# A change to a kernel

A Trainium2 kernel in Tile. Each change is traced through the code before it is run; then its result is given, and at the end why.

## The inputs

From the reference program:

~~~python
D_MODEL = 2048
BATCH = 1
SEQ = 512
DEPTH = 2
DEC_BATCH = 8
DEC_SEQ = 1
PAST_LEN = 2048
PAGE_SIZE = 128
ATT_WIDTH = D_MODEL // 2
RWKV_WIDTH = D_MODEL - ATT_WIDTH
HEAD_DIM = 64
N_Q_HEADS = ATT_WIDTH // HEAD_DIM
N_KV_HEADS = 4
GQA_GROUP = N_Q_HEADS // N_KV_HEADS
KV_WIDTH = N_KV_HEADS * HEAD_DIM
WINDOW = 128
BLOCK = WINDOW
ROT_DIM = HEAD_DIM // 4
ROPE_THETA = 500000.0
RW_HEAD = 64
RW_HEADS = RWKV_WIDTH // RW_HEAD
DECAY_LORA = 64
ICLR_LORA = 64
NORM_EPS = 1e-5
GN_EPS = 64e-5
NEG_BIG = -1e30
Q_OFF = 0
KA_OFF = Q_OFF + ATT_WIDTH
VA_OFF = KA_OFF + KV_WIDTH
R_OFF = VA_OFF + KV_WIDTH
KR_OFF = R_OFF + RWKV_WIDTH
VR_OFF = KR_OFF + RWKV_WIDTH
WD_OFF = VR_OFF + RWKV_WIDTH
AD_OFF = WD_OFF + DECAY_LORA
GA_OFF = AD_OFF + ICLR_LORA
GR_OFF = GA_OFF + ATT_WIDTH
IN_WIDTH = GR_OFF + RWKV_WIDTH
SHIFT_DIM = GA_OFF - R_OFF
kernel_name = "hymba_swa_sink_rwkv7_adaln_step"
_drawn_inputs = setup_inputs
def setup_inputs(seed: int = 0) -> dict:
    key = jax.random.key(seed)
    ks = jax.random.split(key, 25)
    f32 = jnp.float32
    def nrm(k, shape, s):
        return jax.random.normal(k, shape, f32) * s
    return {
        "x_prompt": nrm(ks[0], (BATCH, SEQ, D_MODEL), 1.0),
        "x_sample": nrm(ks[1], (DEC_BATCH, DEC_SEQ, D_MODEL), 1.0),
        "cache_k": nrm(ks[2], (DEPTH, DEC_BATCH, WINDOW, N_KV_HEADS, HEAD_DIM), 1.0),
        "cache_v": nrm(ks[3], (DEPTH, DEC_BATCH, WINDOW, N_KV_HEADS, HEAD_DIM), 1.0),
        "state_wkv": nrm(ks[4], (DEPTH, DEC_BATCH, RW_HEADS, RW_HEAD, RW_HEAD), 1.0),
        "state_shift": nrm(ks[5], (DEPTH, DEC_BATCH, SHIFT_DIM), 1.0),
        "c_prompt": nrm(ks[6], (BATCH, D_MODEL), 1.0),
        "c_sample": nrm(ks[7], (DEC_BATCH, D_MODEL), 1.0),
        "norm_g": 1.0 + nrm(ks[8], (DEPTH, D_MODEL), 0.01),
        "w_ada": nrm(ks[9], (DEPTH, D_MODEL, 3 * D_MODEL), 0.5 * D_MODEL ** -0.5),
        "b_ada": nrm(ks[10], (DEPTH, 3 * D_MODEL), 0.01),
        "w_in": nrm(ks[11], (DEPTH, D_MODEL, IN_WIDTH), D_MODEL ** -0.5),
        "mu_shift": jax.random.uniform(ks[12], (DEPTH, SHIFT_DIM), f32),
        "w0": nrm(ks[13], (DEPTH, RWKV_WIDTH), 0.5),
        "w_decay": nrm(ks[14], (DEPTH, DECAY_LORA, RWKV_WIDTH), 0.1),
        "a0": nrm(ks[15], (DEPTH, RWKV_WIDTH), 0.1),
        "w_iclr": nrm(ks[16], (DEPTH, ICLR_LORA, RWKV_WIDTH), 0.1),
        "k_k": 1.0 + nrm(ks[17], (DEPTH, RWKV_WIDTH), 0.1),
        "k_a": 1.0 + nrm(ks[18], (DEPTH, RWKV_WIDTH), 0.1),
        "r_k": nrm(ks[19], (DEPTH, RW_HEADS, RW_HEAD), 0.1),
        "ln_w": 1.0 + nrm(ks[20], (DEPTH, RWKV_WIDTH), 0.1),
        "ln_b": nrm(ks[21], (DEPTH, RWKV_WIDTH), 0.01),
        "sinks": nrm(ks[22], (DEPTH, N_Q_HEADS), 0.5),
        "w_out": nrm(ks[23], (DEPTH, D_MODEL, D_MODEL), D_MODEL ** -0.5),
        "final_g": 1.0 + nrm(ks[24], (D_MODEL,), 0.01),
    }
def setup_inputs(seed=0):
    import zlib
    import numpy as np
    out = dict(_drawn_inputs(seed))
    spreads = {}
    factors = {'norm_g': 4.019, 'ln_w': 2.931, 'ln_b': 21.444, 'sinks': 30.631, 'final_g': 31.186}
    for name, (base, spread) in spreads.items():
        noise = np.random.default_rng([zlib.crc32(name.encode()), seed]).standard_normal(out[name].shape)
        drawn = base * np.exp(spread * noise) if base else spread * noise
        out[name] = __import__('jax').numpy.asarray(drawn.astype(out[name].dtype))
    for name, factor in factors.items():
        out[name] = (out[name] * factor).astype(out[name].dtype)
    return out
~~~

## The kernel

This version passes the check below. Parts that the changes do not touch are left out, as marked.

~~~python
from contextlib import ExitStack
import numpy as np
import concourse.bass as bass
import concourse.tile as tile
from concourse import mybir
from concourse._compat import with_exitstack
F32 = mybir.dt.float32
F32R = mybir.dt.float32r
AF = mybir.ActivationFunctionType
ALU = mybir.AluOpType
AX = mybir.AxisListType
PSUM = bass.MemoryType.PSUM
DRAM = bass.MemoryType.DRAM
L = 2
D = 2048
KT = 16
T = 512
B = 8
N = T + B
NH = N // 2
SHT = 25
EPS = 1e-5
GN_EPS = 64e-5
NW2 = 68
RAWS = 4
DEC = float(np.exp(-0.5))
T_LORA = 0
T_R, T_KR, T_VR = 1, 2, 3
T_K = 25
T_V = 27
T_Q = 29
T_GR = 37
T_GA = 45
NT = 53
P_MU = 0
P_KK = 25
P_KA = 33
P_RK = 41
P_W0 = 49
P_A0 = 57
P_LNW = 65
P_LNB = 73
P_NG = 81
P_BADA = 97
P_SINK = 145
P_SINKS = 161
NP = 162
C_ID = 0
C_WM = 128
C_AM = 256
C_SEL = 512
C_ID64 = 640
C_ZM = 704
C_RST = 712
C_RC = C_RST + N
C_RS = C_RC + N
C_IDX = C_RS + N
NC = C_IDX + 256
C_BONES = NC
C_CMAT = NC + 128
C_ROT = NC + 256
KO = [8, 9, 10, 11, 12, 13, 14, 15, 0, 1, 2, 3, 4, 5, 6, 7]
EARLY = 3
RELOAD = 4
QA = 5
QS = [(P, m) for P in range(2) for m in range(4)]
def _order():
    o = [("L",)] + [("P", 0, i) for i in range(3)] + [("R", p) for p in range(4)]
    between = [("R", p) for p in range(4, 8)] + [("A", i) for i in range(EARLY)]
    for p in range(1, 8):
        o += [("P", p, i) for i in range(3)] + [between[p - 1]]
    o += [("K", 0), ("V", 0), ("K", 1), ("V", 1)]
    for i, q in enumerate(QS):
        o.append(("Q",) + q)
        if i == QA:
            o.append(("A", EARLY))
    o += [("A", i) for i in range(EARLY + 1, 8)]
    return o
ORDER = _order()
SIDE = 1
DIST = 8
SEQ = 14
ELT = 4
LOG = 30
INV = 95
DEPTH = 3
RMS = 24
NR = 4
GATEGAP = 48
ADAGAP = 40
ADQ = 3
FIRST = 6
LEAD = 14
LEADGAP = 7
W = [0, 0, 8, 8, 12, 12, 12, 24, 8, 12, 4, 16, 4, 4, 30, 4, 4, 4, 4, 4, 4, 4, 8, 8, 8, 6, 24, 24, 95, 8, 4, 4, 14, 14, 14, 12, 12, 16, 30, 8, 12, 12, 4, 20, 12, 30, 8, 30, 8, 12, 4, 8, 20, 8, 12, 12, 12, 4, 8, 30, 24, 8, 12, 12, 8, 8, 8, 4, 16, 8, 30, 4, 12, 7, 4, 8, 12, 6, 12, 6]
class Side:
    def __init__(self):
        self.active = []
        self.count = 0
        self.last = 0
    def add(self, gen):
        self.active.append([self.count, gen])
        return self.active[-1]
    def run(self, item):
        try:
            w = next(item[1])
        except StopIteration:
            self.active.remove(item)
            return
        item[0] = self.count + (w or DIST)
    def tick(self):
        self.count += 1
        if self.count - self.last < SIDE or not self.active:
            return
        item = min(self.active, key=lambda x: x[0])
        if item[0] <= self.count:
            self.last = self.count
            self.run(item)
    def drain(self, until=None):
        while self.active and not (until and until()):
            item = min(self.active, key=lambda x: x[0])
            self.count = max(self.count, item[0])
            self.run(item)
@with_exitstack
def body(ctx, tc, xt, ct, consts, pars, wada, win, wout, lora, sst, swkv, ck, cv, cvn, fing,
         o_y, o_kp, o_vp, o_sp, o_sh, o_ks, o_vs, o_vn, o_ss):
    nc = tc.nc
    ve, se, ge, pe, sy = nc.vector, nc.scalar, nc.gpsimd, nc.tensor, nc.sync
    cpool = ctx.enter_context(tc.tile_pool(name="const", bufs=1))
    wp = ctx.enter_context(tc.tile_pool(name="wp", bufs=4))
    lay = ctx.enter_context(tc.tile_pool(name="lay", bufs=1))
    wk = ctx.enter_context(tc.tile_pool(name="wk", bufs=1))
    sm = ctx.enter_context(tc.tile_pool(name="sm", bufs=4))
    accp = ctx.enter_context(tc.tile_pool(name="accp", bufs=2, space=PSUM))
    psp = ctx.enter_context(tc.tile_pool(name="psp", bufs=4, space=PSUM))
    dp = ctx.enter_context(tc.tile_pool(name="dp", bufs=2, space=DRAM))
    ctx.enter_context(tc.manual_schedule())
    side = Side()
    def t2(shape, name, dt=F32):
        return wk.tile(shape, dt, tag="t2", name=name, bufs=NW2)
    def ps1(name):
        return psp.tile([128, 512], F32, tag="ps", name=name)
    def v2(ap):
        return ap.rearrange("p (a b) -> p a b", a=2)
    cs = t2([128, KT * 32], "cs")
    sy.dma_start(out=cs.rearrange("p (k r) -> p k r", r=32), in_=ct)
    cst = cpool.tile([128, NC], F32, name="cst")
    par = cpool.tile([128, L, NP], F32, name="par")
    fg = cpool.tile([128, KT], F32, name="fg")
    mats = t2([128, 3, 128], "mats")
    sy.dma_start(out=cst[:, 0:128], in_=consts[:, 0:128])
    sy.dma_start(out=par, in_=pars.rearrange("l p c -> p l c"))
    x0 = []
    for k in range(KT):
        x = t2([128, N], "x")
        sy.dma_start(out=x, in_=xt[:, k])
        x0.append(x)
    xs0 = lay.tile([128, KT, B], F32, tag="xs", name="xs", bufs=1)
    one = cpool.tile([128, 1], F32, name="one")
    ve.memset(one, 1.0)
    ident = cst[:, C_ID:C_ID + 128]
    wmask = cst[:, C_WM:C_WM + 128]
    amask = cst[:, C_AM:C_AM + 256]
    selm = cst[:, C_SEL:C_SEL + 128]
    id64 = cst[:, C_ID64:C_ID64 + 64]
    zmask = cst[:, C_ZM:C_ZM + 8].rearrange("p (a m) -> p a m", a=2)
    rst = cst[:, C_RST:C_RST + N]
    rc = cst[:, C_RC:C_RC + N]
    rs = cst[:, C_RS:C_RS + N]
    idx = cst[:, C_IDX:C_IDX + 256].rearrange("p (j t) -> p j t", j=8)
    cT = cpool.tile([128, KT, 32], F32, name="cT")
    ch = t2([128, KT * 32], "ch")
    se.activation(out=ch, in_=cs, func=AF.Tanh, scale=0.5)
    ve.scalar_tensor_tensor(out=ch, in0=ch, scalar=1.0, in1=cs, op0=ALU.add, op1=ALU.mult)
    ve.tensor_scalar(out=cT, in0=ch.rearrange("p (k r) -> p k r", r=32), scalar1=0.5, scalar2=None,
                     op0=ALU.mult)
    hsel = cpool.tile([128, 2], F32, name="hsel")
    sel = cpool.tile([128, 3, 128], F32R, name="sel")
    bones, cmat, rotm = sel[:, 0], sel[:, 1], sel[:, 2]
    bia = cpool.tile([128, 1], F32, name="bia")
    ve.memset(bia, 64 * GN_EPS)
    mhalf = cpool.tile([128, 8], F32, name="mhalf")
    ve.memset(mhalf, -0.5)
    omu = cpool.tile([128, L, SHT], F32, name="omu")
    hwa = cpool.tile([128, L, 16], F32, name="hwa")
    hka = cpool.tile([128, L, 8], F32, name="hka")
    oka = cpool.tile([128, L, 8], F32, name="oka")
    lnw8 = cpool.tile([128, L, 8], F32, name="lnw8")
    nsk = cpool.tile([128, L, 17], F32, name="nsk")
    def derive():
        ve.tensor_copy(hsel, mats[:, 0, 0:128:64])
        ve.tensor_copy(sel, mats)
        ve.tensor_scalar(out=omu, in0=par[:, :, P_MU:P_MU + SHT], scalar1=-1.0, scalar2=1.0,
                         op0=ALU.mult, op1=ALU.add)
        ve.tensor_scalar(out=hwa, in0=par[:, :, P_W0:P_W0 + 16], scalar1=0.5, scalar2=None, op0=ALU.mult)
        ve.tensor_scalar(out=hka, in0=par[:, :, P_KA:P_KA + 8], scalar1=0.5, scalar2=None, op0=ALU.mult)
        ve.tensor_scalar(out=oka, in0=hka, scalar1=-1.0, scalar2=1.0, op0=ALU.mult, op1=ALU.add)
        ve.tensor_scalar(out=lnw8, in0=par[:, :, P_LNW:P_LNW + 8], scalar1=8.0, scalar2=None, op0=ALU.mult)
        ve.tensor_scalar(out=nsk, in0=par[:, :, P_SINK:P_SINK + 17], scalar1=-1.0, scalar2=None, op0=ALU.mult)
    mbd = [[cpool.tile([128, 128], F32, name=f"mbd{i}{j}") for j in range(2)] for i in range(2)]
    for i in range(2):
        for j in range(2):
            ge.memset(mbd[i][j], 0.0)
    mods = [lay.tile([128, 3, KT, 9], F32, tag="mod", name=f"mod{l}", bufs=2) for l in range(L)]
    x1 = dp.tile([128, KT, N], F32, tag="x1", name="x1", bufs=1)
    yd = dp.tile([L, 128, 8, N], F32, tag="yd", name="yd", bufs=1)
    gd = dp.tile([L, 128, KT, N], F32, tag="gd", name="gd", bufs=1)
    def ada(l, blocks, w, ahead, gap):
        mod = mods[l]
        jobs = [(n, k) for n in blocks for k in range(KT)]
        raws = {}
        def load(i):
            if i < len(jobs):
                n, k = jobs[i]
                raws[i] = [t2([128, 512], "rawa") for _ in range(w // 128)]
                for j, raw in enumerate(raws[i]):
                    c = 4 * w * n + 512 * j
                    sy.dma_start(out=raw, in_=wada[l, k * 128:(k + 1) * 128, c:c + 512])
        for i in range(ahead):
            load(i)
        yield gap
        for i, (n, k) in enumerate(jobs):
            if k == 0:
                ap = ps1("adps")
            raw = raws.pop(i)
            for g in range(4):
                pe.matmul(ap[32 * g:32 * g + 32, 0:w], cT[:, k, :],
                          raw[g] if w == 512 else raw[0][:, 128 * g:128 * g + 128],
                          start=(k == 0), stop=(k == KT - 1))
            load(i + ahead)
            if k < KT - 1:
                yield gap
                continue
            asb = t2([128, 512], "asb")
            se.copy(out=asb[:, 0:w], in_=ap[:, 0:w])
            yield W[2]
            q = n * w // 512
            tp = ps1("adT")
            for j in range(w // 128):
                pe.transpose(tp[:, 128 * j:128 * j + 128], asb[:, 128 * j:128 * j + 128], ident)
            for j in range(w // 128):
                ts = slice(j, 16, 4) if w == 512 else slice(4 * (n % 4), 4 * (n % 4) + 4)
                m = mod[:, q, ts]
                bada = par[:, l, P_BADA + 16 * q:P_BADA + 16 * q + 16]
                ve.tensor_tensor(
                    out=m, in0=tp[:, 128 * j:128 * j + 128].rearrange("p (g r) -> p g r", r=32)[:, :, 0:9],
                    in1=bada[:, ts].unsqueeze(2).to_broadcast([128, 4, 9]), op=ALU.add)
                if q == 1:
                    ve.tensor_scalar(out=m, in0=m, scalar1=1.0, scalar2=None, op0=ALU.add)
                    ve.tensor_tensor(out=m, in0=m, in1=par[:, l, P_NG:P_NG + 16][:, ts].unsqueeze(2)
                                     .to_broadcast([128, 4, 9]), op=ALU.mult)
            yield W[3]
    number = {"L": lambda: T_LORA, "P": lambda p, i: 1 + 3 * p + i, "K": lambda i: T_K + i, "V": lambda i: T_V + i,
              "Q": lambda P, m: T_Q + 4 * P + m, "R": lambda i: T_GR + i, "A": lambda i: T_GA + i}
    tiles = [number[it[0]](*it[1:]) for it in ORDER]
    wsrc = [src for l in range(L) for src in [win[l, t] for t in tiles] + [wout[l, t] for t in range(KT)]]
    wseq = []
    for b, n in ((0, FIRST), (NT + KT, 2)):
        wseq += [(b + i, q) for q in range(4) for i in range(n)]
        wseq += [(b + i, q) for i in range(n, NT + KT) for q in range(4)]
        wseq += [(b + i, q, 1) for i in range(NT + KT - 2, NT + KT) for q in range(4)]
    held = [(NT + KT + i, q) for q in range(2) for i in range(2)]
    raws, his, splits = {}, {}, {}
    def load_w(n):
        if n < len(wseq):
            i, q = wseq[n][:2]
            raws[n] = wp.tile([128, 4, 128], F32, tag="raw", name="raw", bufs=RAWS)
            sy.dma_start(out=raws[n], in_=wsrc[i][:, 4 * q:4 * q + 4, :])
    def head_w(n):
        if n < len(wseq):
            if wseq[n] in held:
                his[n] = t2([128, 512], "whi", F32R).rearrange("p (k c) -> p k c", k=4)
            else:
                his[n] = wp.tile([128, 4, 128], F32R, tag="hi", name="hi", bufs=DEPTH + 1)
            se.copy(out=his[n], in_=raws[n])
    def split_w(n):
        if n < len(wseq):
            hi = his.pop(n)
            head_w(n + 1)
            if wseq[n] in held:
                lo = t2([128, 512], "wlo", F32R).rearrange("p (k c) -> p k c", k=4)
            else:
                lo = wp.tile([128, 4, 128], F32R, tag="lo", name="lo", bufs=DEPTH)
            ve.tensor_tensor(out=lo, in0=raws.pop(n), in1=hi, op=ALU.subtract)
            splits[wseq[n]] = (n, hi, lo)
            load_w(n + RAWS)
    def acc_tile(name):
        return accp.tile([128, 2, 512], F32, tag="acc", name=name)
    def quarter(ps, key, hh, hl, k0=0, k1=KT, halves=(0, 1)):
        n, hi, lo = splits[key]
        for k in range(4 * key[1], 4 * key[1] + 4):
            for j, (a, b) in enumerate(((hi, hh[k]), (hi, hl[k]), (lo, hh[k]))):
                for h in halves:
                    stop = k == k1 - 1 and j == 2
                    pe.matmul(ps[:, h, 0:NH], a[:, k % 4], b[:, h * NH:(h + 1) * NH],
                              start=(k == k0 and j == 0), stop=stop)
                    if not stop:
                        side.tick()
        if key not in held or halves[-1]:
            del splits[key]
        if key not in held or not halves[0]:
            split_w(n + DEPTH)
    def gemm(i, hh, hl, name):
        ps = acc_tile(name)
        for q in range(4):
            quarter(ps, (i, q), hh, hl)
        return ps[:, :, 0:NH]
    def part(i, q, hh, hl, sums):
        ps = acc_tile("psS")
        quarter(ps, (i, q), hh, hl, 4 * q, 4 * q + 4)
        if q == 0:
            sums[i] = t2([128, N], "part")
            se.copy(out=v2(sums[i]), in_=ps[:, :, 0:NH])
        else:
            ve.tensor_tensor(out=v2(sums[i]), in0=v2(sums[i]), in1=ps[:, :, 0:NH], op=ALU.add)
    def high(x):
        a = t2([128, N], "xhi", F32R)
        se.copy(out=a, in_=x)
        return a
    def low(x, a):
        b = t2([128, N], "xlo", F32R)
        ve.tensor_tensor(out=b, in0=x, in1=a, op=ALU.subtract)
        return a, b
    def sums(lhsT, ab, h, name):
        p = ps1(name)
        for i in range(2):
            pe.matmul(p[:, 0:NH], lhsT, ab[i][:, h * NH:(h + 1) * NH], start=(i == 0), stop=(i == 1))
        return p[:, 0:NH]
    def sumsq(k, x, acc):
        sq = t2([128, N], "sq")
        se.activation(out=sq, in_=x, func=AF.Square)
        if k == 0:
            ve.tensor_copy(acc, sq)
        else:
            ve.tensor_tensor(out=acc, in0=acc, in1=sq, op=ALU.add)
    def rms(acc, h, rstd):
        c0 = h * NH
        ps = ps1("rms")
        for n in range(2):
            pe.matmul(ps[:, n:n + 1], acc[:, c0 + 128 * n:c0 + 128 * n + 128], one, start=True, stop=True)
        pe.matmul(ps[0:NR, 2:3], acc[:, c0 + 256:c0 + NH], one, start=True, stop=True)
        v = sm.tile([128, 4], F32, tag="rmsv", name="rmsv", bufs=2)
        ve.memset(v, 1.0)
        ve.tensor_scalar(out=v[:, 0:2], in0=ps[:, 0:2], scalar1=1.0 / D, scalar2=EPS, op0=ALU.mult, op1=ALU.add)
        ve.tensor_scalar(out=v[0:NR, 2:3], in0=ps[0:NR, 2:3], scalar1=1.0 / D, scalar2=EPS, op0=ALU.mult,
                         op1=ALU.add)
        r = sm.tile([128, 4], F32, tag="rmsr", name="rmsr", bufs=2)
        ge.tensor_tensor(out=r[:, 0:3], in0=v[:, 0:3], in1=mhalf[:, 0:3], op=ALU.pow)
        yield RMS
        pb = ps1("rmsb")
        for n in range(2):
            pe.matmul(pb[:, 128 * n:128 * n + 128], r[:, n:n + 1].to_broadcast([128, 128]), ident, start=True,
                      stop=True)
        pe.matmul(pb[:, 256:NH], r[0:NR, 2:3].to_broadcast([NR, 128]), ident[0:NR, 0:NR], start=True, stop=True)
        if h:
            se.copy(out=rstd[:, c0:c0 + NH], in_=pb[:, 0:NH])
        else:
            ve.tensor_copy(rstd[:, c0:c0 + NH], pb[:, 0:NH])
        yield 4
    def norm(l, rstd, xb, xs, ks, hh, hl, done, c0=0, c1=T):
        mod = mods[l]
        sl = slice(ks[0], ks[-1] + 1)
        if c1 == T:
            xk = xs[:, sl]
            ve.tensor_tensor(out=xk, in0=xk, in1=rstd[:, T:N].unsqueeze(1).to_broadcast([128, len(ks), B]),
                             op=ALU.mult)
            ve.tensor_tensor(out=xk, in0=xk, in1=mod[:, 1, sl, 1:9], op=ALU.mult)
            ve.tensor_tensor(out=xk, in0=xk, in1=mod[:, 0, sl, 1:9], op=ALU.add)
        xns = {}
        def scaled(k):
            xns[k] = t2([128, T], "xn")
            ve.scalar_tensor_tensor(out=xns[k][:, c0:c1], in0=xb[k][:, c0:c1], scalar=mod[:, 1, k, 0:1],
                                    in1=rstd[:, c0:c1], op0=ALU.mult, op1=ALU.mult)
        scaled(ks[0])
        for k in ks:
            xn = xns.pop(k)[:, c0:c1]
            if not c0:
                hh.append(t2([128, N], "hh", F32R))
                hl.append(t2([128, N], "hl", F32R))
            a, b = hh[k], hl[k]
            se.activation(out=a[:, c0:c1], in_=xn, func=AF.Identity, bias=mod[:, 0, k, 0:1])
            if c1 == T:
                se.copy(out=a[:, T:N], in_=xs[:, k])
            if k < ks[-1]:
                scaled(k + 1)
            ve.scalar_tensor_tensor(out=b[:, c0:c1], in0=xn, scalar=mod[:, 0, k, 0:1], in1=a[:, c0:c1],
                                    op0=ALU.add, op1=ALU.subtract)
            if c1 == T:
                ve.tensor_tensor(out=b[:, T:N], in0=xs[:, k], in1=a[:, T:N], op=ALU.subtract)
            done.append(k)
            yield W[75]
    def layer(l, hh, hl, xprev, xnext, start, after):
        mod = mods[l]
        base = l * (NT + KT)
        sstl = lay.tile([128, SHT, B], F32, tag="sst", name="sstl", bufs=1)
        sy.dma_start(out=sstl, in_=sst[l])
        stash = lay.tile([128, SHT, 9], F32, tag="stash", name="stash", bufs=1)
        dw = lay.tile([128, N], F32R, tag="dw", name="dw")
        da = lay.tile([128, N], F32R, tag="da", name="da")
        ysa = lay.tile([128, 8, B], F32, tag="ysa", name="ysa")
        gsa = lay.tile([128, 8, B], F32, tag="gsa", name="gsa")
        yb = {}
        yo = {}
        def shifted(ps, j, m):
            prev = t2([128, 528], "prev")
            ve.memset(prev[:, 0:1], 0.0)
            se.copy(out=v2(prev[:, 1:N + 1]), in_=ps)
            ve.tensor_copy(stash[:, j, :], ps[:, 1, NH - 9:NH])
            se.activation(out=v2(m), in_=ps, func=AF.Identity, scale=omu[:, l, j:j + 1])
            yield W[4]
            ve.tensor_copy(prev[:, T:N], sstl[:, j, :])
            ve.scalar_tensor_tensor(out=m, in0=prev[:, 0:N], scalar=par[:, l, P_MU + j:P_MU + j + 1], in1=m,
                                    op0=ALU.mult, op1=ALU.add)
        def lora_in(ps):
            dm = t2([128, N], "dm")
            yield from shifted(ps, 24, dm)
            yield W[5]
            se.activation(out=dm[0:64], in_=dm[0:64], func=AF.Tanh)
            se.copy(out=dw[0:64], in_=dm[0:64])
            se.copy(out=da[64:128], in_=dm[64:128])
            yield W[6]
            ve.tensor_tensor(out=dw[64:128], in0=dm[0:64], in1=dw[0:64], op=ALU.subtract)
            ve.tensor_tensor(out=da[0:64], in0=dm[64:128], in1=da[64:128], op=ALU.subtract)
        def chain(p, lw, r, kr, v):
            pc = lambda c: par[:, l, c + p:c + p + 1]
            yield W[7]
            smp = sm.tile([128, 6, B], F32, tag="smp", name="smp", bufs=3)
            rbd = sm.tile([128, B, 2], F32, tag="rbd", name="rbd", bufs=2)
# ... lines 429 to 465 left out
            pend8 = sm.tile([128, 8], F32, tag="pend", name="pend", bufs=3)
# ... lines 467 to 483 left out
            for i, x in enumerate((r, kk, ka, k, v)):
                ge.tensor_copy(smp[:, i], x[:, T:N])
            yield W[17]
            c64 = lambda ap: ap[:, 0:T].rearrange("p (c t) -> p c t", t=64)
            qk = []
            kb = []
            for g in range(2):
# ... lines 491 to 503 left out
                yield W[21]
            bc = lambda ap: ap.unsqueeze(2).to_broadcast([128, B, 64])
            rkh = high(rk)
            at = [[], []]
            d1 = dp.tile([2, 16, 32, 32], F32, tag="d1", name="d1")
            for g in range(2):
                for h in range(2):
# ... lines 511 to 520 left out
                    for b in range(2):
                        sy.dma_start(out=d1[b, 8 * h + 4 * g:8 * h + 4 * g + 4].rearrange("c s t -> s c t"),
                                     in_=a[64 + 32 * b:96 + 32 * b, :, 64 + 32 * b:96 + 32 * b])
            rks = low(rk, rkh)
            yield W[23]
            b2 = rk
            for h in range(2):
                sl = slice(h * NH, (h + 1) * NH)
                ve.tensor_tensor(out=b2[:, sl], in0=sums(bones, rks, h, "bp"), in1=v[:, sl], op=ALU.mult)
                yield W[24]
            f = wk.tile([128, 32, 32], F32, tag="inv", name="f", bufs=1)
            for j in range(4):
                sy.dma_start(out=f[j:128:4], in_=d1.rearrange("b c s t -> (b c) s t"))
            xi = wk.tile([128, 8, 32], F32, tag="xi", name="xi", bufs=1)
            ge.tensor_copy(xi, idx)
            tmp = wk.tile([128, 8, 31], F32, tag="invt", name="tmp", bufs=1)
            kbt = []
            sv = []
            for s in range(31):
                tv = tmp[:, :, 0:31 - s]
                ge.tensor_tensor(out=tv, in0=f[:, s:s + 1, s + 1:32].to_broadcast([128, 8, 31 - s]),
                                 in1=xi[:, :, s:s + 1].to_broadcast([128, 8, 31 - s]), op=ALU.mult)
                ge.tensor_tensor(out=xi[:, :, s + 1:32], in0=xi[:, :, s + 1:32], in1=tv, op=ALU.add)
                if s in (10, 20):
                    g = s // 10 - 1
# ... lines 546 to 551 left out
                if s == 5:
                    ps = ps1("vsT")
                    pe.transpose(ps[0:B, 0:128], smp[:, 4], ident)
                    vrow = sm.tile([B, 128], F32, tag="vrow", name="vrow", bufs=2)
                    se.copy(out=vrow, in_=ps[0:B, 0:128])
                    d3 = dp.tile([B, 128], F32, tag="d3", name="d3")
                    sy.dma_start(out=d3, in_=vrow)
                if s in (15, 25):
                    g = (s - 5) // 10 - 1
                    ps = ps1("vT").rearrange("p (x t) -> p x t", t=128)
                    for e in range(4):
                        c = 4 * g + e
                        pe.transpose(ps[0:64, e, :], v[:, 64 * c:64 * c + 64], ident)
                    b = t2([128, 4, 128], "sv")
                    se.copy(out=b[0:64], in_=ps[0:64])
                    sv.append(b)
                yield W[25] if s < 20 else W[74]
            yield W[26]
            d2 = dp.tile([2, 16, 32, 32], F32, tag="d2", name="d2")
            sy.dma_start(out=d2.rearrange("b c (j i) t -> (b c j) i t", j=4), in_=xi)
            yield W[27]
            xT = []
            for h in range(2):
                a = t2([128, 8, 64], "xT")
                ge.memset(a[96:128, :, 0:32], 0.0)
                for b in range(2):
                    sy.dma_start(out=a[64 + 32 * b:96 + 32 * b, :, 32 * b:32 * b + 32],
                                 in_=d2[b, 8 * h:8 * h + 8].rearrange("c j t -> j c t"))
                xT.append(a)
            yield W[28]
            x1s, pas = [], []
            for h in range(2):
                x1s.append(sm.tile([128, 8, 32], F32, tag="x1", name="x1", bufs=2))
                ve.transpose(out=x1s[h][64:96], in_=xT[h][64:96, :, 0:32])
            yield W[29]
            for h in range(2):
# ... lines 588 to 600 left out
            for c in range(8):
# ... lines 602 to 618 left out
                rr = sm.tile([128, 128], F32, tag="rr", name="rr", bufs=2)
                ve.tensor_copy(rr[64:128], rp)
                yield W[32]
                if c:
                    mp = sm.tile([128, 128], F32, tag="mp", name="mp", bufs=2)
# ... lines 624 to 637 left out
                for h in range(2):
                    hs = slice(64 * h, 64 * h + 64)
                    if c:
                        ve.scalar_tensor_tensor(out=m1[hs, hs], in0=mn[hs], scalar=pend8[hs, c:c + 1],
                                                in1=mp[hs, hs], op0=ALU.mult, op1=ALU.add)
                    else:
                        ve.tensor_scalar(out=m1[hs, hs], in0=mn[hs], scalar1=pend8[hs, c:c + 1],
                                         scalar2=None, op0=ALU.mult)
# ... lines 646 to 723 left out
        def keys(P, ps):
# ... lines 725 to 727 left out
            kS[P] = lay.tile([128, B], F32, tag=f"ks{P}", name="ks")
# ... lines 729 to 740 left out
        def values(P, ps):
            vt = t2([128, N], "vTT")
            se.copy(out=v2(vt), in_=ps)
            sy.dma_start(out=o_vp[l, :, P], in_=vt[:, T - 128:T])
            sy.dma_start(out=o_vn[l, :, P], in_=vt[:, T:N])
            vs = lay.tile([128, B], F32, tag=f"vs{P}", name="vs")
            ve.tensor_copy(vs, vt[:, T:N])
            vT[P] = vs
            yield W[51]
            ps = ps1("vtk").rearrange("p (n c) -> p n c", n=4)
            for n in range(4):
                pe.transpose(ps[:, n, :], vt[:, 128 * n:128 * n + 128], ident)
            vk = t2([128, 4, 128], "vtok")
            se.copy(out=vk, in_=ps)
            vtok[P] = vk
        def attend(P, m, ps):
# ... lines 757 to 779 left out
            for n0 in range(0, 4, 2):
                s = []
                mx = sm.tile([128, 2, 4], F32, tag="mx", name="mx", bufs=4)
                es = sm.tile([128, 2, 4], F32, tag="es", name="es", bufs=4)
# ... lines 784 to 853 left out
        def attend_samples():
            sy.dma_start(out=o_vs[l], in_=cvn[l, :, 1:128, :])
            pn = sm.tile([128, B], F32, tag="pn", name="pn", bufs=1)
            osb = sm.tile([128, 2, B, 4], F32, tag="osb", name="osb", bufs=1)
            osp = sm.tile([128, 2, B, 4], F32, tag="osp", name="osp", bufs=1)
            kc, vc = {}, {}
            def load(b):
                if b < B:
                    kc[b] = t2([128, 2, 132], "ktc")
                    sy.dma_start(out=kc[b][:, :, 0:128], in_=ck[l, :, :, b, :])
                    vc[b] = t2([128, 256], "vc")
                    sy.dma_start(out=vc[b], in_=cv[l, :, b, :])
            load(0)
            yield W[60]
            for b in range(B):
# ... lines 869 to 880 left out
                st4 = sm.tile([128, 4], F32, tag="st4", name="st4", bufs=4)
# ... lines 882 to 906 left out
            z = sm.tile([128, 2, B, 4], F32, tag="z", name="z", bufs=1)
# ... lines 908 to 913 left out
            for P in range(2):
                ve.tensor_tensor(out=osb[:, P], in0=bv[:, P], in1=vT[P].unsqueeze(2).to_broadcast([128, B, 4]),
                                 op=ALU.mult)
                ve.tensor_tensor(out=ysa[:, 4 * P:4 * P + 4].rearrange("p m b -> p b m"), in0=osb[:, P],
                                 in1=osp[:, P], op=ALU.add)
            yield from gate_samples()
        def split_samples(k):
            a, b = yo[k]
            ve.tensor_tensor(out=ysa[:, k], in0=ysa[:, k], in1=gsa[:, k], op=ALU.mult)
            se.copy(out=a[:, T:N], in_=ysa[:, k])
            ve.tensor_tensor(out=b[:, T:N], in0=ysa[:, k], in1=a[:, T:N], op=ALU.subtract)
        def split_y(k, y):
            a = t2([128, N], "yh", F32R)
            b = t2([128, N], "yl", F32R)
            w = N if k >= 8 else T
            se.copy(out=a[:, 0:w], in_=y[:, 0:w])
            yield W[66]
            ve.tensor_tensor(out=b[:, 0:w], in0=y[:, 0:w], in1=a[:, 0:w], op=ALU.subtract)
            yo[k] = (a, b)
            if k < 8 and done_s:
                split_samples(k)
        def gate_samples():
            done_s.append(1)
            for k in [k for k in range(8) if k in yo]:
                split_samples(k)
                yield W[67]
        def gate(k, ps):
            th = t2([128, N], "th")
            se.activation(out=v2(th), in_=ps, func=AF.Tanh, scale=0.5)
            yield W[68]
            ve.scalar_tensor_tensor(out=v2(th), in0=v2(th), scalar=1.0, in1=ps, op0=ALU.add, op1=ALU.mult)
            if k < 8:
                ve.tensor_scalar(out=gsa[:, k], in0=th[:, T:N], scalar1=0.5, scalar2=None, op0=ALU.mult)
            if k in yb:
                yield from gated(k, th)
            else:
                sy.dma_start(out=gd[l, :, k], in_=th)
        def gated(k, th):
            ve.scalar_tensor_tensor(out=th[:, 0:T], in0=yb.pop(k), scalar=0.5, in1=th[:, 0:T], op0=ALU.mult,
                                    op1=ALU.mult)
            yield W[69]
            yield from split_y(k, th)
        def reload():
            for k in range(8, KT):
                y = t2([128, N], "yre")
                sy.dma_start(out=y, in_=yd[l, :, k - 8])
                yield W[70]
                yield from split_y(k, y)
                yield W[71]
        def now(gen):
            side.run(side.add(gen))
        pr = {}
        for t, it in enumerate(ORDER):
            kind, i = it[0], it[1:]
            ps = start(t) if t < (2 if l else FIRST) else gemm(base + t, hh, hl, "ps" + kind)
            if kind == "L":
                now(lora_in(ps))
            elif kind == "P":
                pr[i] = t2([128, N], ("r", "kr", "v")[i[1]])
                now(shifted(ps, 8 * i[1] + i[0], pr[i]))
                if i[1] == 0:
                    lw = sm.tile([128, 2, 128], F32, tag="lw", name="lw", bufs=1)
                    sy.dma_start(out=lw, in_=lora[l, :, :, 128 * i[0]:128 * i[0] + 128])
                if i[1] == 2:
                    side.add(chain(i[0], lw, *(pr.pop((i[0], j)) for j in range(3))))
            elif kind == "K":
                side.add(keys(i[0], ps))
            elif kind == "V":
                side.add(values(i[0], ps))
            elif kind == "Q":
                if i == QS[ADQ]:
                    side.add(ada(l, [2], 512, 1, GATEGAP))
                side.add(attend(*i, ps))
            elif kind == "R":
                now(gate(8 + i[0], ps))
            elif kind == "A":
                if i[0] >= EARLY:
                    side.drain(lambda: i[0] in yb)
                if i[0] == RELOAD:
                    side.drain(lambda: len(done_q) == 8 and len(done_r) == 8)
                    side.add(reload())
                now(gate(i[0], ps))
        sy.dma_start(out=o_sh[l], in_=stash)
        side.drain(lambda: done_s and len(yo) == KT)
        def modulation():
            yield from ada(l + 1, range(2), 512, 1, ADAGAP)
            modulated.append(l + 1)
        if l + 1 < L:
            side.add(modulation())
        acc = lay.tile([128, N], F32, tag="ssq", name="acc", bufs=1)
        xs = lay.tile([128, KT, B], F32, tag="xs", name="xsn", bufs=1)
        yh, yl = [yo[k][0] for k in KO], [yo[k][1] for k in KO]
        xb, xo = [], {}
        added = [0, 0]
        def begin(m):
            xo[m] = t2([128, N], "xo")
            sy.dma_start(out=xo[m], in_=xprev[:, m])
            xb.append(t2([128, N], "xnew"))
        def residual(m, ps, h):
            xn = xb[m]
            c0, c1 = h * NH, NH + h * (T - NH)
            ve.scalar_tensor_tensor(out=xn[:, c0:c1], in0=ps[:, h, 0:c1 - c0], scalar=mod[:, 2, m, 0:1],
                                    in1=xo[m][:, c0:c1], op0=ALU.mult, op1=ALU.add)
            if h:
                ve.tensor_tensor(out=xs[:, m], in0=ps[:, 1, T - NH:NH], in1=mod[:, 2, m, 1:9], op=ALU.mult)
                ve.tensor_tensor(out=xs[:, m], in0=xs[:, m], in1=xo[m][:, T:N], op=ALU.add)
        def finish(m, halves):
            xn = xb[m]
            if halves[-1]:
                ve.tensor_copy(xn[:, T:N], xs[:, m])
                if xnext is not None:
                    sy.dma_start(out=xnext[:, m], in_=xn)
            cols = slice(halves[0] * NH, (halves[-1] + 1) * NH)
            sq = t2([128, N], "sq")
            se.activation(out=sq[:, cols], in_=xn[:, cols], func=AF.Square)
            yield W[72] if m < KT - 1 else 2
            if m:
                ve.tensor_tensor(out=acc[:, cols], in0=acc[:, cols], in1=sq[:, cols], op=ALU.add)
            else:
                ve.tensor_copy(acc, sq)
            for h in halves:
                added[h] += 1
        def then(h):
            while added[h] < KT:
                yield 1
            yield from after(h, acc, xb, xs)
        for m in range(KT - 2):
            begin(m)
            ps = gemm(base + NT + m, yh, yl, "psO")
            for h in range(2):
                residual(m, ps, h)
            now(finish(m, (0, 1)))
        pss = {}
        for h in range(2):
            for m in range(KT - 2, KT):
                if not h:
                    begin(m)
                    pss[m] = acc_tile("psO")
                for q in range(4):
                    quarter(pss[m], (base + NT + m, q) + (1,) * h, yh, yl, halves=(h,))
                residual(m, pss[m], h)
                now(finish(m, (h,)))
            side.add(then(h))
    first = ada(0, [n for q in range(4) for n in (q, 4 + q)], 128, 12, 0)
    next(first)
    acc = lay.tile([128, N], F32, tag="ssq", name="acc0", bufs=1)
    hh, hl, sums0 = [], [], {}
    def channels(q):
        for _ in range(2 * (KT + 1)):
            next(first)
            yield W[73]
        yield from norm(0, rstd, x0, xs0, range(4 * q, 4 * q + 4), hh, hl, [])
    lead = channels(0)
    for k in range(KT):
        sumsq(k, x0[k], acc)
    for _ in range(KT + 1):
        next(lead)
    rstd = t2([128, N], "rstd")
    roots = [rms(acc, h, rstd) for h in range(2)]
    for g in roots + roots:
        next(g)
    sy.dma_start(out=xs0, in_=xt[:, :, T:N])
    for n in range(RAWS):
        load_w(n)
    sy.dma_start(out=mats, in_=consts[:, NC:NC + 384].rearrange("p (i c) -> p i c", i=3))
    sy.dma_start(out=cst[:, 128:NC], in_=consts[:, 128:NC])
    sy.dma_start(out=fg, in_=fing)
    for _ in lead:
        pass
    derive()
    head_w(0)
    for n in range(DEPTH):
        split_w(n)
    for q in range(3):
        follow = channels(q + 1)
        for _ in range(LEAD):
            next(follow)
        side.add(follow)
        for i in range(FIRST):
            part(i, q, hh, hl, sums0)
        side.drain()
    def start0(t):
        part(t, 3, hh, hl, sums0)
        return v2(sums0.pop(t))
    def after0(h, acc, xb, xs):
        if not h:
            rstd1.append(t2([128, N], "rstd"))
        yield from rms(acc, h, rstd1[0])
        while not modulated:
            yield 1
        yield from norm(1, rstd1[0], xb, xs, range(8), hh1, hl1, done[h], h * NH, NH + h * (T - NH))
        if h:
            yield from norm(1, rstd1[0], xb, xs, range(8, KT), hh1, hl1, done[2])
    hh1, hl1, rstd1, modulated, done = [], [], [], [], [[], [], []]
    layer(0, hh, hl, xt, x1, start0, after0)
    started = [acc_tile("psS"), acc_tile("psS")]
    for h, q in [(0, 0), (0, 1), (1, 0), (1, 1), (2, 2), (2, 3)]:
        side.drain(lambda: len(done[h]) >= 4 * (q % 2) + 4)
        for i in range(2):
            quarter(started[i], (NT + KT + i, q), hh1, hl1, halves=(0, 1) if h == 2 else (h,))
    def after1(h, acc, xb, xs):
        if not h:
            out.append(t2([128, N], "rstd"))
        yield from rms(acc, h, out[0])
        c0, c1 = h * NH, h * NH + NH
        for k in range(KT):
            if not h:
                out.append(t2([128, N], "yo"))
            o = out[1 + k]
            if h and k % 3 == 2:
                ge.tensor_scalar(out=o[:, c0:c1], in0=xb[k][:, c0:c1], scalar1=fg[:, k:k + 1], scalar2=None,
                                 op0=ALU.mult)
                ge.tensor_tensor(out=o[:, c0:c1], in0=o[:, c0:c1], in1=out[0][:, c0:c1], op=ALU.mult)
            else:
                ve.scalar_tensor_tensor(out=o[:, c0:c1], in0=xb[k][:, c0:c1], scalar=fg[:, k:k + 1],
                                        in1=out[0][:, c0:c1], op0=ALU.mult, op1=ALU.mult)
            sy.dma_start(out=o_y[:, k, c0:c1], in_=o[:, c0:c1])
            yield 4
    out = []
    layer(1, hh1, hl1, x1, None, lambda t: started[t][:, :, 0:NH], after1)
    side.drain()
def _q_heads():
    return [[8 * P + 4 * u + m for u in range(2)] for P in range(2) for m in range(4)]
def _columns():
    r = np.arange
    cols = [r(4608, 4736)]
    for p in range(8):
        cols += [o + 128 * p + r(128) for o in (1536, 2560, 3584)]
    cols += [1024 + r(128), 1152 + r(128), 1280 + r(128), 1408 + r(128)]
    heads = [np.concatenate([64 * h + r(64) for h in hs]) for hs in _q_heads()]
    cols += heads
    cols += [5760 + 128 * p + r(128) for p in range(8)]
    cols += [4736 + h for h in heads]
    rows = heads + [1024 + 128 * p + r(128) for p in range(8)]
    return np.concatenate(cols), np.concatenate([rows[k] for k in KO])
def _constants():
    f = np.float32
    c = np.zeros((128, NC + 384), f)
    p = np.arange(128)
    c[:, C_ID:C_ID + 128] = np.eye(128)
    blk = (p[:, None] // 64 == p[None] // 64).astype(f)
    c[:, C_BONES:C_BONES + 128] = blk
    c[:, C_CMAT:C_CMAT + 128] = np.eye(128) - blk / 64
# ... lines 1157 to 1161 left out
    c[:, C_ROT:C_ROT + 128] = rot
    s, t = np.arange(64)[:, None], np.arange(64)[None]
    c[0:64, C_WM:C_WM + 64] = s <= t
    c[64:128, C_WM:C_WM + 64] = s <= t
    c[0:64, C_WM + 64:C_WM + 128] = s < t
    c[64:128, C_WM + 64:C_WM + 128] = s < t
    kj = np.arange(256)[None]
    rel = 128 + p[:, None] - kj
    c[:, C_AM:C_AM + 256] = np.where((rel >= 0) & (rel <= 128), 0.0, -1e30)
    c[:, C_SEL:C_SEL + 128] = (p[:, None] // 32) % 2 == p[None] // 64
    c[:, C_ID64:C_ID64 + 64] = p[:, None] % 64 == np.arange(64)[None]
    zm = np.zeros((128, 2, 4), f)
    for kv in range(4):
# ... lines 1175 to 1192 left out
    c[:, C_IDX:NC] = np.tile(np.eye(32).reshape(4, 256), (32, 1))
# ... lines 1194 to 1229 left out
_OUTS = [
# ... lines 1231 to 1240 left out
def _results(r):
    tr = lambda x, *ax: np.ascontiguousarray(np.transpose(x, ax))
    y = tr(r["y"], 2, 1, 0).reshape(N, D)
    cache = lambda x: tr(x.reshape(L, 2, 64, 2, 128), 0, 4, 3, 1, 2).reshape(L, 1, 128, 4, 64)
    sp = tr(r["sp"].reshape(L, 8, 2, 64, 64), 0, 1, 2, 4, 3).reshape(L, 1, 16, 64, 64)
    sh = tr(r["sh"], 0, 3, 2, 1).reshape(L, 9, SHT * 128)
    ks = tr(r["ks"].reshape(L, 2, 64, 2, B, 128), 0, 4, 5, 3, 1, 2).reshape(L, B, 128, 4, 64)
    vn = tr(r["vn"].reshape(L, 2, 64, 2, B), 0, 4, 3, 1, 2).reshape(L, B, 1, 256)
    vs = np.concatenate([r["vs"], vn], axis=2).reshape(L, B, 128, 4, 64)
    ss = tr(r["ss"].reshape(L, 8, 2, 64, B, 64), 0, 4, 1, 2, 5, 3).reshape(L, B, 16, 64, 64)
    return (y[None, 0:T], y[T:, None], cache(r["kp"]), cache(r["vp"]), sp, sh[:, 0:1], ks, vs, ss, sh[:, 1:9])
def kernel(**inputs):
# ... lines 1253 to 1258 left out
    for name, a in _arrays(inputs).items():
        arrays[f"in_{name}_dram"] = a
        args.append(nc.dram_tensor(f"in_{name}_dram", a.shape, _mybir.dt.from_np(a.dtype), kind="ExternalInput").ap())
    for name, shape in _OUTS:
        args.append(nc.dram_tensor(f"out_{name}_dram", shape, F32, kind="ExternalOutput").ap())
# ... lines 1264 to 1268 left out
~~~

## The check

Each version is built for the chip and then run in the instruction-level simulator with its race detector on. The run must end, and the outputs must be finite and agree with the reference within bounds. A version can fail by a data race, a semaphore race, a deadlock, NaN or inf, wrong values, a read of memory that it has not written, or a refusal by the build. The simulator fills memory that was never written with NaN and refuses most reads of bytes that still belong to an earlier tile. Tile gives a tile its slot at its first write; tiles of one tag take their slots in the order in which the code first writes them, while other ready work may be reordered; a deadlock over slots is found when the kernel is built.

## Change 1, to the kernel above

~~~diff
--- before.py
+++ after.py
@@ -85,6 +85,9 @@
 INV = 95
 DEPTH = 3
 RMS = 24
+HQ = 3
+PN = (1, 3)
+ADDED = 20
 NR = 4
 GATEGAP = 48
 ADAGAP = 40
@@ -259,7 +262,7 @@
         wseq += [(b + i, q) for q in range(4) for i in range(n)]
         wseq += [(b + i, q) for i in range(n, NT + KT) for q in range(4)]
         wseq += [(b + i, q, 1) for i in range(NT + KT - 2, NT + KT) for q in range(4)]
-    held = [(NT + KT + i, q) for q in range(2) for i in range(2)]
+    held = [(NT + KT + i, q) for q in range(HQ) for i in range(2)]
     raws, his, splits = {}, {}, {}
     def load_w(n):
         if n < len(wseq):
@@ -369,7 +372,7 @@
         xns = {}
         def scaled(k):
             xns[k] = t2([128, T], "xn")
-            ve.scalar_tensor_tensor(out=xns[k][:, c0:c1], in0=xb[k][:, c0:c1], scalar=mod[:, 1, k, 0:1],
+            (ge if k % 4 in PN else ve).scalar_tensor_tensor(out=xns[k][:, c0:c1], in0=xb[k][:, c0:c1], scalar=mod[:, 1, k, 0:1],
                                     in1=rstd[:, c0:c1], op0=ALU.mult, op1=ALU.mult)
         scaled(ks[0])
         for k in ks:
@@ -1036,6 +1039,7 @@
         def then(h):
             while added[h] < KT:
                 yield 1
+            yield ADDED
             yield from after(h, acc, xb, xs)
         for m in range(KT - 2):
             begin(m)
@@ -1101,14 +1105,14 @@
         yield from rms(acc, h, rstd1[0])
         while not modulated:
             yield 1
-        yield from norm(1, rstd1[0], xb, xs, range(8), hh1, hl1, done[h], h * NH, NH + h * (T - NH))
+        yield from norm(1, rstd1[0], xb, xs, range(4 * HQ), hh1, hl1, done[h], h * NH, NH + h * (T - NH))
         if h:
-            yield from norm(1, rstd1[0], xb, xs, range(8, KT), hh1, hl1, done[2])
+            yield from norm(1, rstd1[0], xb, xs, range(4 * HQ, KT), hh1, hl1, done[2])
     hh1, hl1, rstd1, modulated, done = [], [], [], [], [[], [], []]
     layer(0, hh, hl, xt, x1, start0, after0)
     started = [acc_tile("psS"), acc_tile("psS")]
-    for h, q in [(0, 0), (0, 1), (1, 0), (1, 1), (2, 2), (2, 3)]:
-        side.drain(lambda: len(done[h]) >= 4 * (q % 2) + 4)
+    for h, q in [(h, q) for h in range(2) for q in range(HQ)] + [(2, q) for q in range(HQ, 4)]:
+        side.drain(lambda: len(done[h]) >= 4 * (q - HQ * (h == 2)) + 4)
         for i in range(2):
             quarter(started[i], (NT + KT + i, q), hh1, hl1, halves=(0, 1) if h == 2 else (h,))
     def after1(h, acc, xb, xs):
~~~

### Trace

1. The hunks, in order.
- Constants: adds `HQ = 3`, `PN = (1, 3)`, `ADDED = 20`.
- `held`: grows from quarters 0..1 to 0..2 of weight tiles 69 and 70 (`NT + KT + i`). Their `hi` and `lo` come from tag "t2" instead of `wp` tags "hi" and "lo".
- `scaled`: the `scalar_tensor_tensor` writing `xns[k]` moves to GpSimd for `k % 4` in (1, 3). It reads `xb[k]`, `mod[:, 1, k, 0:1]` and `rstd`.
- `then`: one more `yield ADDED` before `after`; emission order only.
- `after0`: the half-wise `norm` covers k 0..11, the full-width `norm` k 12..15.
- The `started` loop: new (h, q) list and new drain threshold; touches both "acc" PSUM slots, `hh1`, `hl1`, `done`.

2. Operands of the moved instruction. `xb[k]` is `t2([128, N], "xnew")` or `x0[k]`, `rstd` is `t2([128, N], "rstd")`, `mod` is a `lay` tile, `xns[k]` is `t2([128, T], "xn")`. All are fp32 SBUF tiles starting at partition 0. `rstd` is copied out of `pb` by `se.copy` or `ve.tensor_copy`, so the PSUM ban on GpSimd is not touched. Memory spaces are legal.

3. Is the instruction legal on that engine? The new call is `ge.scalar_tensor_tensor(out, in0, scalar=<pointer>, in1, op0=ALU.mult, op1=ALU.mult)`. The Trainium skill, "VectorE: DVE Perf Modes", names `scalar_tensor_tensor` among Vector instructions whose SBUF start partitions the back end compares. Whether GpSimd has it, the Trainium skill does not say. The printed code carries evidence. In `after1` the same computation is written for both engines. The Vector arm is one `ve.scalar_tensor_tensor(out=o[:, c0:c1], in0=xb[k][:, c0:c1], scalar=fg[:, k:k + 1], in1=out[0][:, c0:c1], op0=ALU.mult, op1=ALU.mult)`. The GpSimd arm is two instructions, `ge.tensor_scalar(...)` then `ge.tensor_tensor(...)`. Every printed `ge` compute call is `memset`, `tensor_copy`, `tensor_scalar` or `tensor_tensor`. A kernel tuned this finely splitting exactly this product on GpSimd points to the fused form being unavailable there. This is an inference, and the suspicion stays open.

4. When the moved instruction is first met. `channels(0)` calls `norm(0, rstd, x0, xs0, range(0, 4), hh, hl, [])`. `scaled(0)` has `0 % 4 = 0` and stays on Vector. Inside the loop at k = 0, `scaled(k + 1)` has k = 1, in `PN`, so the GpSimd form is emitted in the first `norm` of layer 0. It recurs at k = 3, 5, 7 up to 15, on every schedule.

5. Neighbours on GpSimd, if it builds. `xns[1]` is read by `se.activation(out=a[:, c0:c1], in_=xn, ...)` and by `ve.scalar_tensor_tensor(out=b[:, c0:c1], in0=xn, ...)`, both cross-engine edges on a Tile tile. The preceding Pool work is the `mbd` memsets and `ge.tensor_tensor(out=r[:, 0:3], ...)` in `rms`; the new instruction reads neither, and `rstd` reaches it through the Scalar and Vector copies. Only `[:, c0:c1]` of `xn` is written and `xn = xns.pop(k)[:, c0:c1]` is all that is read. No race or unwritten read arises here.

6. The `started` loop by hand. The list is (0,0), (0,1), (0,2), (1,0), (1,1), (1,2), (2,3). Thresholds are 4, 8, 12 on `done[0]`, 4, 8, 12 on `done[1]`, and `4 * (3 - 3) + 4 = 4` on `done[2]`. `norm` for h = 0 appends k 0..11 to `done[0]` and allocates `hh1[0..11]` under `if not c0`. For h = 1, `c0 = 260`, `c1 = 512 = T`, so no allocation happens, and the sample columns 512..519 are written under `if c1 == T`. The last call has `c0 = 0`, allocates `hh1[12..15]` and gives `done[2]` four entries. Quarter 2 reads `hh[8..11]`, half 0 after `done[0]` reaches 12 and half 1 after `done[1]` reaches 12. Each read follows its write. The `xs` scaling covers slices 0:12 and 12:16, once each.

7. Could `hh1` indices go out of order? `hh.append` for k 12..15 comes in the h = 1 generator after twelve k of its own, each of which indexes `hh[k]` allocated by the h = 0 generator. `then(0)` is added before the half-1 matmuls of the last two output tiles, 96 matmuls with ticks, and both generators get the same extra delay of 20. If both wait in `while not modulated`, `min(self.active, ...)` picks the earlier due count and breaks ties by list order, where `then(0)` stands first. Both then yield `W[75]` per k, so h = 0 keeps its lead at each k. The order holds.

8. PSUM accumulation. `start=(k == k0 and j == 0)` fires at k = 0 for half 0 in (0,0) and for half 1 in (1,0). The `acc` tile is [128, 2, 512] fp32, one bank per half, so neither start clears the other's bits. `stop` fires at k = 15 in (2,3) for both halves. Each half receives quarters 0, 1, 2, 3 once.

9. `splits` bookkeeping. Layer 1's `wseq` begins (69,0), (70,0), (69,1), (70,1), (69,2), (70,2), (69,3), (70,3), (71,0); call the first index s. The last layer-0 quarters split s, s+1, s+2. With `halves=(0,)` a held key is kept and `split_w(n + DEPTH)` runs, so the six h = 0 calls split s+3 to s+8. With `halves=(1,)` the key is deleted and nothing is split. Keys (69,3) and (70,3) are not held; they are deleted and split s+9, s+10. Then (71,0) at s+8 is present for `gemm`. During the h = 1 pass the `wp` tags hold lo for s+6..s+8 (3 of 3 slots) and hi for s+6..s+9 (4 of 4). `split_w(s+9)` needs the slots of s+6, whose matmuls have just been emitted. The rings close exactly.

10. The "t2" ring of 68 slots at the layer boundary. Live at the end of the h = 0 pass: 16 `xnew`, 1 `rstd`, 24 `hh`/`hl`, 12 held weight tiles, up to 2 `xn`, which is 55. The old code had 16 + 1 + 16 + 8 + 2 = 43. While the last output matmuls still run, 32 `yh`/`yl`, 16 `xnew`, 2 `xo` and up to 8 held tiles are live, near 58, and `then(0)` may add `hh` pairs in that window. If the pool fills, the h = 0 `norm` waits until the half-1 output matmuls free `yh`/`yl`; those matmuls need `wp` splits on Vector and Scalar queued behind the stalled `norm` under `manual_schedule`. The `yield ADDED` delays that `norm` by 20 ticks, which lowers the count. A slot deadlock is possible but depends on tick counts and the `ada` tiles, and the exact total cannot be formed by hand. SBUF size does not grow, as `NW2` is unchanged.

11. Weighing. Indices, thresholds, accumulation flags and the weight rings of steps 6 to 9 are consistent. Two suspicions remain. The slot pressure of step 10 is possible and arises only at the layer boundary. The engine change of step 3 is met on every schedule at k = 1 of the first `norm`, and the two-instruction GpSimd arm in `after1` weighs against the fused form being accepted there. The forecast is that the build refuses `scalar_tensor_tensor` on GpSimd; a pass is the next most likely outcome, ahead of a slot deadlock.

Verdict before the run: the build refuses it (chance of passing: 30 in 100).

### Result

The version was refused by the build.

~~~text
ValueError: I-485: Engine Pool is invalid for TensorScalarPtr instruction. Must be DVE. A scalar_tensor_tensor runs only on the Vector engine (DVE), and the compiler refuses the program. Use nc.vector.scalar_tensor_tensor
  line 1085, in body: for _ in lead:
  line 1069, in channels: yield from norm(0, rstd, x0, xs0, range(4 * q, 4 * q + 4), hh, hl, [])
  line 388, in norm: scaled(k + 1)
  line 375, in scaled: (ge if k % 4 in PN else ve).scalar_tensor_tensor(out=xns[k][:, c0:c1], in0=xb[k][:, c0:c1], scalar=mod[:, 1, k, 0:1],
~~~

## Trying a fix

Steps 3 and 4 found it. The message's "Engine Pool is invalid" is the engine choice in `scaled`, line 375, reached at `scaled(k + 1)`, line 388, where k + 1 = 1 is first in `PN`. A repair needs the product in GpSimd's accepted instructions, as `after1` has it.

~~~diff
--- before.py
+++ after.py
@@ -373,6 +373,11 @@
         def scaled(k):
             xns[k] = t2([128, T], "xn")
-            (ge if k % 4 in PN else ve).scalar_tensor_tensor(out=xns[k][:, c0:c1], in0=xb[k][:, c0:c1], scalar=mod[:, 1, k, 0:1],
-                                    in1=rstd[:, c0:c1], op0=ALU.mult, op1=ALU.mult)
+            xc = xns[k][:, c0:c1]
+            if k % 4 in PN:
+                ge.tensor_scalar(out=xc, in0=xb[k][:, c0:c1], scalar1=mod[:, 1, k, 0:1], scalar2=None, op0=ALU.mult)
+                ge.tensor_tensor(out=xc, in0=xc, in1=rstd[:, c0:c1], op=ALU.mult)
+            else:
+                ve.scalar_tensor_tensor(out=xc, in0=xb[k][:, c0:c1], scalar=mod[:, 1, k, 0:1],
+                                        in1=rstd[:, c0:c1], op0=ALU.mult, op1=ALU.mult)
         scaled(ks[0])
         for k in ks:
~~~

GpSimd now gets only the two forms that `after1` already gives it, with the same two products in the same order and no new tile. The in-place second product is ordered by Tile. The hidden risk is the slot pressure of step 10. Left-out code could add more, but a pass is likely. Chance of passing: 86 in 100.

The patched version passed the check.

The run confirms that the split form in `scaled` builds and that the outputs agree in the simulator; it was not run on a chip. The patch cures the fault and gives up no part of the change: `PN`, `HQ` and `ADDED` keep their values, and GpSimd keeps its share of the products. The feared slot deadlock did not occur. No other printed `ge` call uses the fused form. The sentence "A repair needs the product in GpSimd's accepted instructions" holds only for a repair that keeps the product on GpSimd: putting it back on `ve` would also satisfy the rule, but would take back that part of the change.

## Why change 1 failed

The rule that decides comes from the message: "A scalar_tensor_tensor runs only on the Vector engine (DVE)". It concerns the engine, so fp32 operands in SBUF do not satisfy it. Before the change `scaled` called `ve.scalar_tensor_tensor` for each k, which kept these lines within the rule.

On a chip. The build refuses this version, so no program exists and nothing reaches a chip.

The trace in hindsight. Step 3 decided it, by inference from the two-instruction GpSimd arm in `after1`; the message confirms that inference. Step 4 located the first site.

Step 7 is false in "96 matmuls with ticks": the half-1 pass emits 2 × 4 × 4 × 3 = 96 matmuls, but the two with `stop` skip `side.tick()`, so 94 tick.

Step 10 overcounts in "up to 8 held tiles are live, near 58": the last layer-0 quarters split s, s+1 and s+2, which makes three `lo` and, through `head_w(n + 1)`, four `hi`, so at most 7 held tiles and a sum of at most 57. The slot deadlock of step 10 was a guess. The patched version keeps `HQ = 3`, `ADDED = 20` and `NW2 = 68` and passes, so it has no such deadlock.

To carry over. When a change moves an instruction from `ve` to `ge`, check that GpSimd has that instruction, not only that its operands are in SBUF. `scalar_tensor_tensor` runs only on Vector; on GpSimd the same product can be written as a `tensor_scalar` and a `tensor_tensor`.
